# A change to a kernel

A Trainium2 kernel in raw Bass. Each change is traced through the code before it is run; then its result is given, and at the end why.

## The inputs

From the reference program:

~~~python
D_MODEL = 1024
BATCH = 1
SEQ = 256
DEPTH = 2
PLE_DIM = 256
D_FF = 2816
LN_EPS = 1e-5
DEEPNORM_ALPHA = (2 * DEPTH) ** 0.25
DEEPNORM_BETA = (8 * DEPTH) ** -0.25
MACARON_W = 0.5
RW_HEADS = 8
RW_HEAD = 64
RW_WIDTH = RW_HEADS * RW_HEAD
RW_DECAY_LORA = 64
RW_AAA_LORA = 64
RW_GATE_LORA = 160
RW_GN_EPS = 1e-5 * RW_HEAD
GLA_HEADS = 4
GLA_DK = 64
GLA_DV = 128
GLA_GATE_LORA = 16
GLA_GATE_NORM = 16.0
GLA_CHUNK = 64
GDN_HEADS = 4
GDN_DK = 128
GDN_DV = 128
GDN_CONV = 4
GDN_CHUNK = 64
HEAD_NORM_EPS = 1e-6
L2_EPS = 1e-6
N_BRANCH = 3
BRANCH_WIDTH = 512
RW_SPLITS = (RW_WIDTH, RW_WIDTH, RW_WIDTH, RW_DECAY_LORA, RW_AAA_LORA, RW_GATE_LORA)
GLA_SPLITS = (GLA_HEADS * GLA_DK, GLA_HEADS * GLA_DK, GLA_HEADS * GLA_DV, GLA_GATE_LORA, GLA_HEADS * GLA_DV)
GDN_QKV = GDN_HEADS * (2 * GDN_DK + GDN_DV)
GDN_SPLITS = (GDN_QKV, GDN_HEADS, GDN_HEADS, GDN_HEADS * GDN_DV)
RW_IN = sum(RW_SPLITS)
D_IN = sum(GROUP_SPLITS)
GRID_W = 64
CTX_LEN = 256
N_MIXERS = 2
def setup_inputs(seed=0):
    out = dict(first_inputs(seed))
    for name, value in second_inputs(seed + 1).items():
        if name != "x":
            out[name + "_2"] = value
    return out
def setup_inputs(seed=0):
    import zlib
    import numpy as np
    out = dict(_drawn_inputs(seed))
    spreads = {}
    factors = {'rw_w2': 8.0,
     'rw_a0': 8.0,
     'rw_a2': 3.638,
     'rw_k_k': 8.0,
     'rw_k_a': 8.0,
     'rw_r_k': 3.361,
     'rw_gn_g': 8.0,
     'rw_gn_b': 8.0,
     'gla_gk_w2': 8.0,
     'gla_norm_g': 8.0,
     'gdn_a_log': 3.57,
     'gdn_norm_g': 8.0,
     'ctx_2': 2.802,
     'norm_mix_w_2': 3.761,
     'attn_q_norm_2': 8.0,
     'attn_k_norm_2': 8.0,
     'hgrn_out_norm_2': 6.819,
     'norm_ffn_w_2': 3.311}
    for name, (base, spread) in spreads.items():
        noise = np.random.default_rng([zlib.crc32(name.encode()), seed]).standard_normal(out[name].shape)
        drawn = base * np.exp(spread * noise) if base else spread * noise
        out[name] = jnp.asarray(drawn.astype(out[name].dtype))
    for name, factor in factors.items():
        out[name] = (out[name] * factor).astype(out[name].dtype)
    return out
~~~

## The kernel

This version passes the check below. Parts that the changes do not touch are left out, as marked.

~~~python
from contextlib import ExitStack
import numpy as np
import concourse.bass as bass
from concourse import mybir
F32 = mybir.dt.float32
U32 = mybir.dt.uint32
ACT = mybir.ActivationFunctionType
ALU = mybir.AluOpType
AX = mybir.AxisListType
P = 128
D = 1024
KT = D // P
SEQ = 256
CTX = 256
DEPTH = 2
# ... lines 16 to 18 left out
ALPHA = (2 * DEPTH) ** 0.25
# ... lines 20 to 22 left out
PLE = 256
# ... lines 24 to 28 left out
class Side:
    def __init__(self, eng):
        self.e, self.raised, self.seen = eng, {}, {}
        self.wait_ge, self.sem_inc = eng.wait_ge, eng.sem_inc
    def up(self, sem, n=1):
        self.raised[sem.name] = self.raised.get(sem.name, 0) + n
        return n
    def sent(self, sem):
        return self.raised[sem.name]
    def due(self, sem, n=1):
        self.seen[sem.name] = self.seen.get(sem.name, 0) + n
        return self.seen[sem.name]
# ... lines 41 to 54 left out
def constants():
# ... lines 56 to 71 left out
    at, cols, n = {}, [], 0
    for name, m in parts.items():
        at[name] = (n, m.shape[1])
        cols.append(m.astype(np.float32))
        n += m.shape[1]
    at["causal2"] = (at["strictU"][0], 2 * P)
    return at, np.ascontiguousarray(np.concatenate(cols, 1))
CST_AT, CST = constants()
CST_COLS = CST.shape[1]
def two_blocks(nc, a, out):
    ctx = ExitStack()
    with ctx:
        def sb(name, shape, dt=F32):
            return ctx.enter_context(nc.sbuf_tensor(name, shape, dt))
        def sem(name):
            return ctx.enter_context(nc.semaphore(name))
        L_ready = sem("L_ready")
        PT_ready = sem("PT_ready")
        a_ready = sem("a_ready")
        act_bank_filled = sem("act_bank_filled")
# ... lines 92 to 97 stand in the diff
        block_used = sem("block_used")
        bonus_in_ready = sem("bonus_in_ready")
        brT_ready = sem("brT_ready")
# ... lines 101 to 122 left out
        dve_step = sem("dve_step")
# ... lines 124 to 149 left out
        ln_used = sem("ln_used")
# ... lines 151 to 205 left out
        x_turned = sem("x_turned")
# ... lines 207 to 216 left out
        hid_sums = sem("hid_sums")
# ... lines 218 to 221 left out
        x_sums = sem("x_sums")
# ... lines 223 to 229 left out
        xtok = sb("xtok", [P, 2, D])
        ctok = sb("ctok", [P, 2, D])
        xT = sb("xT", [P, KT, 512])
# ... lines 233 to 255 left out
        arena = sb("arena", [P, arena_cols])
        def at(off, *shape):
            n = int(np.prod(shape))
            assert off + n <= arena_cols, (off, shape, arena_cols)
            v = arena[:, off:off + n]
            if len(shape) == 2:
                v = v.rearrange("p (a b) -> p a b", a=shape[0])
            if len(shape) == 3:
                v = v.rearrange("p (a b c) -> p a b c", a=shape[0], b=shape[1])
            if len(shape) == 4:
                v = v.rearrange("p (a b c d) -> p a b c d", a=shape[0], b=shape[1], c=shape[2])
            return v
        hid = arena[:, 0:FT * 512]
        silu_buf = at(FT * 512, 2, 512)
        block = ctx.enter_context(nc.Block())
        def k_rows(w, c0, n):
            return w.rearrange("(k p) n -> p k n", p=P)[:, :, c0:c0 + n]
# ... lines 273 to 278 left out
        def sp_program(eng):
            sp = Side(eng)
            blocks = [0]
            def load(*parts):
                n = blocks[0]
                eng.wait_ge(block_used, sp.due(block_used))
                for k0, c0, src in parts:
# ... lines 286 to 289 left out
                    else:
                        dst = ring[:, n % RING, k0:k0 + kk, c0:c0 + w]
                    eng.dma_start(dst, src).then_inc(block_landed[n % RING], 16)
                blocks[0] += 1
                block_parts.append(len(parts))
            def ffn(w_gate, g0, w_up, u0, w_down, modulation=None, marks=(), seven=True):
                mine = []
# ... lines 297 to 306 stand in the diff
                        load((0, 0, k_rows(w_down, 512 * half, 512)[:, k0:min(k0 + 8, FT)]))
# ... lines 308 to 328 stand in the diff
                wide(W[l], GLA0, 1024)
                wide(W[l], GLA0 + 1040, 512)
                load((0, 0, k_rows(W[l], GLA0 + 1024, 16)), (0, 16, k_rows(W[l], GDN0 + 1536, 8)))
                wide(W[l], GDN0, 1536)
                wide(W[l], GDN0 + 1544, 512)
                for n in range(3):
                    wide(W[l], GATE0 + 1024 * n, 1024)
# ... lines 336 to 342 stand in the diff
                modulation(IN_TRANSITION[l][3])
        class Tensor(Side):
            def __init__(self, eng):
                super().__init__(eng)
                self.blocks = self.ada = self.ffns = 0
# ... lines 348 to 357 left out
            def block(self, parts=1):
                n = self.blocks % RING
                self.landed[n] = self.landed.get(n, 0) + 16 * parts
                self.wait_ge(block_landed[n], self.landed[n])
                self.blocks += 1
                return ring[:, n]
            def used(self):
                self.to_release += 1
        def pe_program(eng):
            pe = Tensor(eng)
# ... lines 368 to 371 left out
        def pe_turn_x(pe, tts, banks):
            for tt, src in tts:
# ... lines 374 to 382 left out
        def pe_T(pe, blk, banks, c0, widths, T=SEQ, x=None):
            x = xT if x is None else x
            per = 512 // T
            for g in range(0, len(widths), per):
# ... lines 387 to 389 left out
                for j, w in enumerate(mine):
                    for k in range(KT):
                        mm = pe.mm(bank[0:w, j * T:(j + 1) * T], blk[:, k, c0:c0 + w],
# ... lines 393 to 397 left out
                    c0 += w
        def pe_tok(pe, blk, banks, c0, w, lhs, tts=(0, 1), K=KT, start=True, last=True, opened=None):
            if opened is None:
                opened = []
                for _ in tts:
                    pe.wait_ge(banks.freed, banks.next_free())
                    opened.append(banks.free_bank())
            for tt, bank in zip(tts, opened):
                for k in range(K):
                    mm = pe.mm(bank[:, 0:w], lhs(k, tt), blk[:, k, c0:c0 + w], start and k == 0, last and k == K - 1)
# ... lines 408 to 412 left out
        def x_lhs(k, tt):
            return xT[:, k, tt * P:(tt + 1) * P]
        def hid_lhs(T):
            return lambda k, tt: hid[:, k * T + tt * P:k * T + (tt + 1) * P]
        def pe_ffn(pe, T, between):
            tts = tuple(range(T // P))
            pe.wait_ge(xT_ready, pe.due(xT_ready))
            for b in range(FT // 2):
                between(b)
                blk = pe.block(2)
# ... lines 423 to 425 left out
                pe.used()
            pe.wait_ge(hidden_ready, pe.due(hidden_ready))
            for half in range(2):
                opened = None
                for k0 in range(0, FT, 8):
                    n = min(8, FT - k0)
                    blk = pe.block()
                    lhs = hid_lhs(T)
                    opened = pe_tok(pe, blk, to_dve, 0, 512, lambda k, tt: lhs(k0 + k, tt), tts, n, k0 == 0,
                                    k0 + n == FT, opened)
                    pe.used()
        GROUPS = ((0, 4), (4, 8), (8, 11))
        DOWN_ORDER = (1, 2, 6, 5, 3, 4, 7)
        f_hid = at(0, 11, 2, SEQ)
        f_S = at(11 * 512, 3, 11, P)
        f_x = at(11 * 512 + 33 * P, 4, 4, P)
        f_c = at(11 * 512 + 33 * P + 2048, 4, 2, P)
        f_s = at(11 * 512 + 33 * P + 3072, 4, 256)
        f_sum = at(11 * 512 + 33 * P + 4096, 2, 512)
# ... lines 445 to 450 stand in the diff
        def down_parts(blk, n):
            w = blk[:, 0:2 * n].rearrange("p (k i) n -> p k i n", i=2)
# ... lines 453 to 458 left out
        def x_parts():
            return [[xT[:, 4 * i:4 * i + 4, P * m:P * m + P] for i in range(2)] for m in range(2)]
        def hid_parts(p0, p1):
            return [[f_hid[:, p0:p1, i, P * m:P * m + P] for i in range(2)] for m in range(2)]
        def pe_ffn7(pe, between, in_down=None):
# ... lines 464 to 467 left out
            A = x_parts()
            S1, S2, S3, S4 = (f_x[:, i] for i in range(4))
            for b in range(11):
# ... lines 471 to 473 left out
                blk = pe.block(2)
# ... lines 475 to 485 left out
                product(chain, B[0][0], A[0][0], True, True)
                if b:
                    pe.wait_ge(combined, 4 * (n - 1) + 3)
                product(single, B[1][0], A[0][1], True)
                pe.wait_ge(T_sums, 4 * (17 * f + b) + 1)
                if b == 0:
                    pe.wait_ge(x_sums, f + 1)
                product(pair, T1, S1, True)
                pe.wait_ge(products_kept, 4 * n + 1)
                pe.wait_ge(T_sums, 4 * (17 * f + b) + 2)
                product(chain, T2, S2)
                pe.wait_ge(combined, 4 * n + 1)
                pe.wait_ge(T_sums, 4 * (17 * f + b) + 3)
                product(single, T4, A[1][1], True)
                pe.wait_ge(products_kept, 4 * n + 2)
                product(pair, B[1][1], S4)
                pe.wait_ge(products_kept, 4 * n + 3)
                pe.wait_ge(T_sums, 4 * (17 * f + b) + 4)
                product(chain, B[0][1], S3)
                pe.used()
            for half in range(2):
# ... lines 507 to 510 left out
                for j, (p0, p1) in enumerate(GROUPS):
# ... lines 512 to 514 left out
                    blk = pe.block()
                    pe.wait_ge(hid_sums, 3 * f + j + 1)
                    H = hid_parts(p0, p1)
                    hS1, hS2, hS4 = (f_S[:, i, p0:p1] for i in range(3))
                    B = down_parts(blk, p1 - p0)
                    T1, T2, T4 = T_views(11 + 3 * half + j, p1 - p0)
                    operands = {1: (H[0][0], B[0][0]), 2: (H[0][1], B[1][0]), 6: (hS2, T2), 5: (hS1, T1),
                                3: (hS4, B[1][1]), 4: (H[1][1], T4), 7: (H[1][0], B[0][1])}
                    for i in DOWN_ORDER:
# ... lines 524 to 530 left out
                        which, c0 = place[i]
                        for k in range(p1 - p0):
                            mm = pe.mm(banks[which][:, c0:c0 + 256], x[:, k], w[:, k], j == k == 0 and c0 == 0,
                                       j == 2 and k == p1 - p0 - 1)
# ... lines 535 to 540 left out
                    pe.used()
# ... lines 542 to 578 left out
        def dve_T(dve, f, t):
# ... lines 580 to 585 left out
            else:
                p0, p1 = GROUPS[(t - 11) % 3]
                B = down_parts(ring[:, n % RING], p1 - p0)
                T1, T2, T4 = T_views(t, p1 - p0)
# ... lines 590 to 605 stand in the diff
            dve.ffns += 1
            def up_product(b):
                ins = v.tensor_tensor(f_hid[:, b].rearrange("p i (m t) -> p (i m) t", m=2), f_c[:, :, 0], f_c[:, :, 1],
# ... lines 609 to 618 stand in the diff
                ins.then_inc(combined, dve.up(combined))
                dve.wait_ge(combined, dve.sent(combined))
            for b in range(11):
                n = 11 * f + b
                single, pair = psum[2], psum[3]
                if b:
                    dve.wait_ge(quarter_silu, n)
                    up_product(b - 1)
# ... lines 627 to 646 stand in the diff
                banks = psum[0:4] if half else psum[4:8]
                dve.wait_ge(down_block, 4 * f + 2 * half + 1)
                dve_T(dve, f, 13 + 3 * half)
# ... lines 650 to 656 left out
                def add(out_, a_, b_, done=dve_step):
                    v.tensor_tensor(out_, a_, b_, ALU.add).then_inc(done, dve.up(done))
                    dve.wait_ge(done, dve.sent(done))
# ... lines 660 to 677 left out
        def act_turn_x(act, tts):
            for tt, _ in tts:
                for q in range(2):
                    act.wait_ge(to_act.filled, to_act.next_filled())
                    bank = to_act.filled_bank()
                    ins = act.e.copy(xT[:, 4 * q:4 * q + 4, tt * P:(tt + 1) * P],
# ... lines 684 to 686 left out
                act.sem_inc(x_turned, act.up(x_turned))
# ... lines 688 to 715 left out
        def dve_residual_norm(dve, scale, gated=None, early=None):
            v = nc.vector
            for half in range(2):
                for tt in range(2):
                    x = xtok[:, tt, half * 512:(half + 1) * 512]
# ... lines 721 to 732 left out
        def dve_tile_done(dve, half, tt):
            dve_half_stats(dve, xtok[:, tt, half * 512:(half + 1) * 512], tt, half)
            if half:
                dve_normalize(dve, xtok[:, tt], tt)
                dve.sem_inc(x_ready, dve.up(x_ready))
        def ffn_residual(dve, scale):
            def apply(half, tt, y, complete):
                x = xtok[:, tt, half * 512:(half + 1) * 512].rearrange("p (a n) -> p a n", a=2)
# ... lines 741 to 750 left out
        def dve_normalize(dve, x, tt):
# ... lines 752 to 758 left out
            v.reciprocal(small[:, 4:5], small[:, 3:4]).then_inc(dve_step, dve.up(dve_step))
            dve.wait_ge(dve_step, dve.sent(dve_step))
# ... lines 761 to 769 stand in the diff
                ins = v.scalar_tensor_tensor(out=x, in0=x, scalar=gain, in1=lnp[:, 0], op0=ALU.mult, op1=ALU.mult)
                ins.then_inc(dve_step, dve.up(dve_step))
                dve.wait_ge(dve_step, dve.sent(dve_step))
# ... lines 773 to 779 stand in the diff
            if (l, n) != (DEPTH - 1, 3):
                dve_ln_turn(dve, l, n, 1, 1)
        def dve_ffn_layer_norm(dve, l, n, early_rows, in_down=None):
            dve_ffn7(dve, ffn_residual(dve, 0.5), early_rows, in_down)
# ... lines 784 to 795 stand in the diff
                act.e.activation(small[:, 3:4], small[:, 2:3], ACT.Sqrt).then_inc(std_ready, act.up(std_ready))
                act.wait_ge(std_ready, act.sent(std_ready))
# ... lines 798 to 801 left out
        def act_ln_turn(act, l, n, tt, qs, between=None):
            for q in qs:
                act.wait_ge(to_act.filled, to_act.next_filled())
                bank = to_act.filled_bank()
                for k in range(4):
                    g, b = ln_gb(l, n, 4 * q + k)
                    ins = act.e.activation(xT[:, 4 * q + k, tt * P:(tt + 1) * P], bank[:, k * P:(k + 1) * P], ACT.Identity,
                                           scale=g, bias=b)
                    done = to_act.freed if k == 3 else act_step
                    ins.then_inc(done, act.up(done))
                    act.wait_ge(done, act.sent(done))
                    if between and q == 0 and k == 2:
                        between()
            act.sem_inc(x_turned, act.up(x_turned))
# ... lines 816 to 818 left out
        def dve_ln_turn(dve, l, n, tt, q):
            dve.wait_ge(to_dve.filled, to_dve.next_filled())
            bank = to_dve.filled_bank()
            for k in range(4):
                g, b = ln_gb(l, n, 4 * q + k)
                ins = nc.vector.tensor_scalar(xT[:, 4 * q + k, tt * P:(tt + 1) * P], bank[:, k * P:(k + 1) * P], g, b,
                                              ALU.mult, ALU.add)
                done = to_dve.freed if k == 3 else dve_step
                ins.then_inc(done, dve.up(done))
                dve.wait_ge(done, dve.sent(done))
            dve.sem_inc(xT_dve_ready, dve.up(xT_dve_ready))
        def act_transition(act, l, n):
# ... lines 831 to 834 left out
            if products:
                act_ada_product(act)
# ... lines 837 to 840 left out
            for _ in range(products - 1):
                act_ada_turn(act)
                act_ada_product(act)
            if products:
                act_ada_turn(act)
        def pe_transition(pe, l, n):
            pe_turn_x(pe, X2[:1], (to_act, to_act))
            products = IN_TRANSITION[l][n]
            if products:
                pe_ada_product(pe)
            pe_turn_x(pe, X2[1:], (to_act, to_dve))
            for _ in range(products - 1):
                pe_ada_turn(pe)
                pe_ada_product(pe)
            if products:
                pe_ada_turn(pe)
            pe.wait_ge(xT_dve_ready, pe.due(xT_dve_ready))
        X2 = [(0, xtok[:, 0]), (1, xtok[:, 1])]
        class Bump:
            def __init__(self, start):
                self.o = start
            def __call__(self, *shape):
                v = at(self.o, *shape)
# ... lines 864 to 882 left out
        def gate_at(tt, half):
            k = 4 * tt + 2 * half
            return xT[:, k:k + 2, SEQ:512]
        MU, W0, A0, KKR, KAR, RKR, GKB, CONV, NROWS = 0, 15, 19, 23, 27, 31, 35, 37, 85
        OMKA = 88
        def pool_mix(pool, l):
# ... lines 889 to 913 left out
            pool.wait_ge(ln_used, pool.due(ln_used))
# ... lines 915 to 932 left out
        AR = at(w.o, 4, 4, SEQ)
# ... lines 934 to 949 left out
        def pe_mix(pe, l):
# ... lines 951 to 956 left out
            blk = pe.block()
            pe_T(pe, blk, to_dve, 0, [P, P, 32])
            pe.used()
            for _ in range(3):
                blk = pe.block()
                pe_T(pe, blk, to_dve, 0, [P] * 4)
                pe.used()
# ... lines 964 to 980 left out
            blk = pe.block()
            pe_T(pe, blk, to_act, 0, [P] * 4)
            pe.used()
# ... lines 984 to 989 left out
            blk = pe.block()
# ... lines 991 to 1223 left out
        def dve_rwkv(dve):
# ... lines 1225 to 1232 left out
            for gi, group in enumerate(groups):
# ... lines 1234 to 1240 left out
                v.tensor_tensor(sq[0:n, 0:len(group), 1:SEQ], d3[:, :, 0:SEQ - 1], d3[:, :, 1:SEQ],
                                       ALU.subtract).then_inc(dve_step, dve.up(dve_step))
# ... lines 1243 to 1262 left out
            v.tensor_tensor(eLx[:], eL[:], sw[:], ALU.subtract).then_inc(L_ready, dve.up(L_ready))
# ... lines 1264 to 1669 left out
        def dve_gla(dve):
# ... lines 1671 to 1698 left out
            v.tensor_tensor(gkend.rearrange("p (n t) -> p n t", t=C), b3[:, :, C - 1:C].broadcast_to([P, 8, C]),
                                   b3, ALU.subtract).then_inc(gb_ready, dve.up(gb_ready))
# ... lines 1701 to 1870 left out
        def dve_conv(dve):
            v = nc.vector
            for t in range(12):
# ... lines 1874 to 1884 left out
                for s in (1, 2, 3):
                    ins = v.scalar_tensor_tensor(out=y[:, s:], in0=x[:, 0:SEQ - s], scalar=tap(3 - s), in1=y[:, s:],
                                                 op0=ALU.mult, op1=ALU.add)
                    done = conv_ready if s == 3 else dve_step
                    ins.then_inc(done, dve.up(done))
                    dve.wait_ge(done, dve.sent(done))
# ... lines 1891 to 1897 left out
        def dve_gdn(dve):
# ... lines 1899 to 1936 left out
            for tt in range(2):
# ... lines 1938 to 1945 left out
                ins = (v.tensor_tensor(ddec[:, tt], dG[:, tt].rearrange("p (h n) -> p h n", h=4),
                                             G_s[:, 4 * tt:4 * tt + 4].unsqueeze(2).broadcast_to([P, 4, P]), ALU.subtract))
# ... lines 1948 to 1951 left out
                for c in range(2):
                    r_ = slice(64 * c, 64 * c + 64)
                    end = dG[:, tt].rearrange("p (h n) -> p h n", h=4)[r_, :, 64 * c + 63]
                    ins = v.tensor_tensor(kend_s[r_, 4 * tt:4 * tt + 4], end, G_s[r_, 4 * tt:4 * tt + 4], ALU.subtract)
# ... lines 1956 to 2065 left out
        def pe_gdn(pe):
# ... lines 2067 to 2111 left out
            for tt in range(2):
                for c in range(2):
# ... lines 2114 to 2139 left out
                    for h in range(4):
                        s_ = slice(h * P, (h + 1) * P)
                        mm = pe.mm(bank[:, s_], dk_tok[r_, tt, s_], dX[r_, s_])
# ... lines 2143 to 2149 stand in the diff
        p_gate = pl(2, 2, 512)
        def pool_ple(pool, l):
            pool.e.dma_start(p_tok[:], a["p"][l, 0].rearrange("(t p) d -> p t d", p=P)).then_inc(p_landed, 16)
        def pe_ple(pe, between_halves=None):
# ... lines 2154 to 2156 left out
            for k in range(2):
                for tt in range(2):
                    o = k * SEQ + tt * P
                    mm = pe.turn(bank[:, o:o + P], p_tok[:, tt, k * P:(k + 1) * P])
# ... lines 2161 to 2163 left out
            blk = pe.block()
# ... lines 2165 to 2167 left out
            pe.used()
            pe.wait_ge(xT_ready, pe.due(xT_ready))
            for half in range(2):
                if half and between_halves:
                    between_halves()
                blk = pe.block()
                pe_tok(pe, blk, to_act, 0, 512, x_lhs)
                pe.used()
# ... lines 2176 to 2204 left out
        xn = [at(HID, 2, D), at(F_END, 2, D)]
# ... lines 2206 to 2210 left out
        stream_tok = (xtok, ctok)
        SH1, SC1, GT1, SH2, SC2, GT2 = range(6)
        ADA_BLOCKS = DEPTH * 6 * D // 512
        ada_rows = at(arena_cols - 2 * P, 2, P)
# ... lines 2215 to 2235 stand in the diff
            bank = to_act.free_bank()
            pe.turn(bank[:, 0:P], ada_rows[:, pe.ada % 2]).then_inc(to_act.filled, 1)
            pe.ada += 1
        def ffn_ada(marks, product, turn):
            def between(b):
                if b - 1 in marks:
                    turn()
# ... lines 2243 to 2254 stand in the diff
            bank = to_act.filled_bank()
            n = act.ada
            ins = act.e.copy(modp[:, 8 * n:8 * n + 8].rearrange("p (j s) -> p j s", s=2),
                             bank[:, 0:P].rearrange("p (j m) -> p j m", j=4)[:, :, 0:2])
            ins.then_inc(to_act.freed, act.up(to_act.freed))
            act.wait_ge(to_act.freed, act.sent(to_act.freed))
            act.ada += 1
# ... lines 2262 to 2286 left out
        def act_first_loads(act):
            act.e.dma_start(rows[0:8, :], a["c_2"][0].rearrange("(r p) -> r p", p=P)).then_inc(c_landed, 16)
            act.e.dma_start(rows[8:16, :], a["c_ctx_2"].rearrange("(r p) -> r p", p=P)).then_inc(c_landed, 16)
            act.e.dma_start(xtok[:], a["x"][0].rearrange("(t p) d -> p t d", p=P)).then_inc(x_landed, 16)
# ... lines 2291 to 2316 left out
        def act_norm_evict(act, l, which, streams):
            for s in streams:
                for q in range(4):
                    act.wait_ge(to_act.filled, to_act.next_filled())
                    bank = to_act.filled_bank()
                    for j in range(2):
                        kt = 2 * q + j
                        sh = mod[:, l, (SH1, SH2)[which] * KT + kt, s:s + 1]
                        ins = act.e.activation(xT[:, kt, s * SEQ:(s + 1) * SEQ], bank[:, j * SEQ:(j + 1) * SEQ],
# ... lines 2326 to 2362 left out
        def dve_gate_diagonals(dve, l, which, streams, diag):
            for i, (s, q) in enumerate(gate_groups(streams)):
                k0 = which * KT + 4 * q
                ins = nc.vector.tensor_tensor(
                    diag[:, i].rearrange("p (k n) -> p k n", k=4), ident.unsqueeze(1).broadcast_to([P, 4, P]),
                    mod[:, l, k0:k0 + 4, s:s + 1].broadcast_to([P, 4, P]), ALU.mult)
                ins.then_inc(diag_ready, dve.up(diag_ready))
                dve.wait_ge(diag_ready, dve.sent(diag_ready))
        def dve_gate_rows(dve, l, which, streams, diag):
            dve_gate_diagonals(dve, l, which, streams, diag)
# ... lines 2373 to 2386 left out
        def ffn_gated_residual(dve):
            v = nc.vector
            def apply(half, tt, y, complete):
                if half == tt == 0:
                    dve.wait_ge(gate_rows_ready, dve.due(gate_rows_ready))
                c_ = slice(half * 512, (half + 1) * 512)
                x = xtok[:, tt, c_]
                ins = v.tensor_tensor(gtmp7.rearrange("p (a n) -> p a n", a=2), y,
                                      lnp[:, 0, c_].rearrange("p (a n) -> p a n", a=2), ALU.mult)
                ins.then_inc(dve_step, dve.up(dve_step))
                dve.wait_ge(dve_step, dve.sent(dve_step))
                v.tensor_tensor(x, x, gtmp7, ALU.add).then_inc(dve_step, dve.up(dve_step))
                dve.wait_ge(dve_step, dve.sent(dve_step))
                if complete:
                    dve_half_stats(dve, x, tt, half)
            return apply
# ... lines 2403 to 2428 left out
        gtmp_row = at(HID + 4 * D, 512)
        diag = at(HID + 4 * D + 512, 4, 512)
        diag7 = at(F_END + 2048 + 512, 2, 512)
        gtmp7 = at(F_END + 2048 + 1536, 512)
# ... lines 2433 to 2439 left out
        qT = xT
        Pb = t(2, 2, 512)
        PT = t(2, 4, SEQ)
        asq = at(t.o, QKH * 64)
        rope_t = Pb[:].rearrange("p a b c -> p (a b c)")
        qkn = at(t.o + QKH * 64, 2, 64)
        am = at(t.o + QKH * 64 + P, 64)
        adiag = at(t.o + QKH * 64 + P + 64, 4, 512)
# ... lines 2448 to 2620 left out
        def dve_attention(dve):
# ... lines 2622 to 2626 left out
            for tt in QKV_ORDER:
# ... lines 2628 to 2649 left out
                if tt < 2:
# ... lines 2651 to 2667 left out
                    v.tensor_tensor(x1, tmp(0), tmp(1), ALU.subtract).then_inc(dve_step, dve.up(dve_step))
# ... lines 2669 to 2944 left out
        def dve_hgrn(dve):
# ... lines 2946 to 2948 left out
            for back in range(2):
# ... lines 2950 to 2968 left out
                if back:
                    v.tensor_tensor(Q3, F3, z[:, 1], ALU.subtract).then_inc(ctx_diff_ready, dve.up(ctx_diff_ready))
# ... lines 2971 to 2996 left out
                if back:
                    v.tensor_tensor(hQ.rearrange("p (n t) -> p n t", t=C), F4[:, :, C - 1:C].broadcast_to([P, n, C]),
                                           F4, ALU.subtract).then_inc(dve_step, dve.up(dve_step))
# ... lines 3000 to 3020 left out
                v.tensor_tensor(hkF.rearrange("p (n t) -> p n t", t=C), b4[:, :, end:end + 1].broadcast_to([P, n, C]),
                                       b4, ALU.subtract).then_inc(gb_ready, dve.up(gb_ready))
# ... lines 3023 to 3033 left out
                for i in range(4):
# ... lines 3035 to 3037 left out
                    for b_ in range(2):
                        o = ho[r_, tt, 512 * b_:512 * b_ + 512]
# ... lines 3040 to 3047 left out
                    for b_ in range(2):
                        dve.wait_ge(to_dve.filled, to_dve.next_filled())
                        bank = to_dve.filled_bank()
                        for j in range(4):
                            h = 4 * b_ + j
# ... lines 3053 to 3072 left out
        def second_loads(load, wide, ffn):
            wide(a["attn_w_qkv_2"][0], 0, 1536)
            wide(a["attn_w_o_2"][0], 0, D)
            ffn(a["ffn_w_in_2"][0], 0, a["ffn_w_in_2"][0], D_FF, a["ffn_w_out_2"][0], seven=False)
            w_ = a["hgrn_w_in_2"][0]
            for c0 in (2 * D, 4 * D, 0, 3 * D, D):
                wide(w_, c0, D)
            wide(a["hgrn_w_o_2"][0], 0, D)
            ffn(a["ffn_w_in_2"][1], 0, a["ffn_w_in_2"][1], D_FF, a["ffn_w_out_2"][1])
# ... lines 3082 to 3104 left out
        def second_pe(pe):
# ... lines 3106 to 3111 left out
            pe_ffn7(pe, gate_rows_at(lambda: pe_gate_rows(pe, (0,), diag7, to_act)))
# ... lines 3113 to 3124 left out
        def dve_parameters(dve):
# ... lines 3126 to 3141 left out
            v.tensor_tensor(lbc[:, 0:8], lbc[:, 0:8], m_, ALU.subtract).then_inc(dve_step, dve.up(dve_step))
            dve.wait_ge(dve_step, dve.sent(dve_step))
            ins = v.tensor_tensor(lbc[:, 8:16], lbc[:, 8:16], m_, ALU.subtract)
# ... lines 3145 to 3158 left out
            v.tensor_tensor(lb, lbc[:, 16:24], lbc[:, 24:32], ALU.subtract).then_inc(dve_step, dve.up(dve_step))
# ... lines 3160 to 3162 left out
        def second_dve(dve):
            v = nc.vector
            dve_norm_mod(dve, (0,))
            dve_attention(dve)
            dve_ffn(dve, 512, lambda: dve_gate_rows(dve, 0, GT2, (0, 1), diag))
            dve_gated_residual(dve, (0, 1), gtmp_row)
# ... lines 3169 to 3175 stand in the diff
                ins = v.scalar_tensor_tensor(out=xtok[:, tt], in0=xtok[:, tt], scalar=small[:, 4:5], in1=lnp[:, 1],
                                                    op0=ALU.mult, op1=ALU.mult)
# ... lines 3178 to 3190 left out
        def second_pool(pool):
            e = pool.e
            pool.wait_ge(ln_used, pool.due(ln_used))
# ... lines 3194 to 3200 left out
            e.dma_start(lnp[:, 1], a["final_norm_w_2"].rearrange("(a n) -> a n", a=1).broadcast_to([P, D])
                        ).then_inc(final_norm_landed, 16)
        def first_pe(pe):
# ... lines 3204 to 3210 stand in the diff
                pe_transition(pe, l, 0)
                pe_mix(pe, l)
                pe_transition(pe, l, 1)
                pe_ffn7(pe, ada[1], (lambda j: pe_parameters(pe, j)) if last else None)
# ... lines 3215 to 3217 left out
                    pe_transition(pe, l, 3)
        def first_act(act):
# ... lines 3220 to 3226 stand in the diff
                act_transition(act, l, 0)
                act_mix(act, l)
                act_transition(act, l, 1)
                act_ffn7(act, ada[1], (lambda: act_parameters(act)) if last else None)
# ... lines 3231 to 3238 left out
            act_std(act)
        def first_dve(dve):
# ... lines 3241 to 3253 stand in the diff
                dve_ffn_layer_norm(dve, l, 2, rows_after, (lambda: dve_parameters(dve)) if last else None)
                if last:
# ... lines 3256 to 3258 left out
                if last:
                    dve_ln_rows(dve, 1.0)
        def first_pool(pool):
# ... lines 3262 to 3266 left out
            for l in range(DEPTH):
                if l:
                    pool.wait_ge(ln_used, pool.due(ln_used))
                ln(l, 0)
                pool_mix(pool, l)
                for n in range(1, 4):
                    if n > 1:
                        pool.wait_ge(ln_used, pool.due(ln_used))
# ... lines 3275 to 3279 left out
        @block.sync
        def _(eng):
            sp_program(eng)
        @block.tensor
        def _(eng):
            pe_program(eng)
        @block.scalar
        def _(eng):
            act = Side(eng)
            act.silus = act.gates = act.ada = act.ada_rows = act.ffns = 0
# ... lines 3290 to 3294 left out
        @block.vector
        def _(eng):
            dve = Side(eng)
# ... lines 3298 to 3303 left out
        @block.gpsimd
        def _(eng):
            pool = Side(eng)
            first_pool(pool)
            second_pool(pool)
NAMES = ["x", "p", "ln_g", "ln_b", "ffn_w1", "ffn_w3", "ffn_w2", "w_in", "rw_mu", "rw_w0", "rw_w2", "rw_a0", "rw_a2",
         "rw_g2", "rw_k_k", "rw_k_a", "rw_r_k", "rw_gn_g", "rw_gn_b", "gla_gk_w2", "gla_gk_b", "gla_norm_g",
         "gdn_conv_w", "gdn_a_log", "gdn_dt_bias", "gdn_norm_g", "w_branch", "w_o", "ple_w_gate", "ple_w_proj", "c_2",
         "ctx_2", "c_ctx_2", "ada_w_2", "ada_b_2", "norm_mix_w_2", "norm_ffn_w_2", "attn_w_qkv_2", "attn_q_norm_2",
# ... lines 3313 to 3326 left out
~~~

## The check

Each version is built for the chip and then run in the instruction-level simulator with its race detector on. The run must end, and the outputs must be finite and agree with the reference within bounds. A version can fail by a data race, a semaphore race, a deadlock, NaN or inf, wrong values, a read of memory that it has not written, or a refusal by the build. The simulator fills memory that was never written with NaN and refuses most reads of bytes that still belong to an earlier tile.

## Change 1, to the kernel above

~~~diff
--- before.py
+++ after.py
@@ -92,6 +92,8 @@
         act_bank_freed = sem("act_bank_freed")
         act_step = sem("act_step")
         ada_ready = sem("ada_ready")
+        ada_used = sem("ada_used")
+        ada_landed = sem("ada_landed")
         ada_rows_ready = sem("ada_rows_ready")
         beta_ready = sem("beta_ready")
         bk_tok_ready = sem("bk_tok_ready")
@@ -297,10 +299,10 @@
                 if seven:
                     ffn_blocks.append(mine)
                 for b in range(FT // 2):
-                    if b in marks:
-                        modulation(1)
                     mine.append(blocks[0])
                     load((0, 0, k_rows(w_gate, g0 + 256 * b, 256)), (0, 256, k_rows(w_up, u0 + 256 * b, 256)))
+                    if b in marks:
+                        modulation()
                 for half in range(2):
                     for k0 in range(0, FT, 8):
                         mine.append(blocks[0])
@@ -308,21 +310,28 @@
             def wide(w, c0, n):
                 for c in range(c0, c0 + n, 512):
                     load((0, 0, k_rows(w, c, min(512, c0 + n - c))))
-            first_loads(load, wide, ffn)
+            first_loads(eng, load, wide, ffn)
             second_loads(load, wide, ffn)
             eng.wait_ge(result_ready, 2)
             eng.dma_start(out[0].rearrange("(t p) d -> p t d", p=P), xtok[:]).then_inc(result_stored, 16)
             eng.wait_ge(result_stored, 16)
         W = a["w_in"]
         RW0, GLA0, GDN0, GATE0 = 0, 1824, 3376, 5432
-        def first_loads(load, wide, ffn):
+        def first_loads(eng, load, wide, ffn):
             ada = iter([(n // 12, n % 12 * 512) for n in range(DEPTH * 6 * D // 512)])
+            homes = [0]
             def modulation(n):
                 for _ in range(n):
                     l2, c0 = next(ada)
                     wide(a["ada_w_2"][l2], c0, 512)
+            def modulation_at_home():
+                l2, c0 = next(ada)
+                if homes[0]:
+                    eng.wait_ge(ada_used, homes[0])
+                homes[0] += 1
+                eng.dma_start(f_ada[:], k_rows(a["ada_w_2"][l2], c0, 512)).then_inc(ada_landed, 16)
             for l in range(DEPTH):
-                ffn(a["ffn_w1"][l, 0], 0, a["ffn_w3"][l, 0], 0, a["ffn_w2"][l, 0], modulation, IN_FFN[0])
+                ffn(a["ffn_w1"][l, 0], 0, a["ffn_w3"][l, 0], 0, a["ffn_w2"][l, 0], modulation_at_home, IN_FFN[0])
                 modulation(IN_TRANSITION[l][0])
                 wide(W[l], 1536, 288)
                 wide(W[l], 0, 1536)
@@ -336,7 +345,7 @@
                     load((None, 0, k_rows(a["w_branch"][l, n], 0, 1024)))
                 wide(a["w_o"][l], 0, 1024)
                 modulation(IN_TRANSITION[l][1])
-                ffn(a["ffn_w1"][l, 1], 0, a["ffn_w3"][l, 1], 0, a["ffn_w2"][l, 1], modulation, IN_FFN[1])
+                ffn(a["ffn_w1"][l, 1], 0, a["ffn_w3"][l, 1], 0, a["ffn_w2"][l, 1], modulation_at_home, IN_FFN[1])
                 modulation(IN_TRANSITION[l][2])
                 load((None, 0, k_rows(a["ple_w_proj"][l], 0, 1024)))
                 wide(a["ple_w_gate"][l], 0, 1024)
@@ -445,6 +454,7 @@
         f_u = at(11 * 512 + 33 * P + 5120, 256)
         f_T = at(11 * 512 + 33 * P + 5376, 2, 3, 1024)
         F_END = 11 * 512 + 33 * P + 5376 + 6144
+        f_ada = at(F_END, 8, 512)
         def up_parts(blk):
             w = blk.rearrange("p k (m j n) -> p k m j n", m=2, j=2)
             return [[w[:, 4 * i:4 * i + 4, :, j] for j in range(2)] for i in range(2)]
@@ -590,16 +600,17 @@
             for out_, a_, b_ in ((T1, B[0][1], B[0][0]), (T2, B[1][1], T1), (T4, B[1][0], T2), (B[0][1], B[1][1], B[0][1])):
                 v.tensor_tensor(out_, a_, b_, ALU.subtract).then_inc(T_sums, dve.up(T_sums))
                 dve.wait_ge(T_sums, dve.sent(T_sums))
-        def dve_four_sums(dve, A, S1, S2, S3, S4, done):
-            v = nc.vector
-            for out_, a_, b_, op in ((S1, A[1][0], A[1][1], ALU.add), (S2, S1, A[0][0], ALU.subtract),
-                                     (S3, A[0][0], A[1][0], ALU.subtract), (S4, A[0][1], S2, ALU.subtract)):
-                v.tensor_tensor(out_, a_, b_, op).then_inc(dve_step, dve.up(dve_step))
-                dve.wait_ge(dve_step, dve.sent(dve_step))
-            dve.sem_inc(done, dve.up(done))
+        def four_sums(A, S1, S2, S3, S4):
+            return ((S1, A[1][0], A[1][1], ALU.add), (S2, S1, A[0][0], ALU.subtract),
+                    (S3, A[0][0], A[1][0], ALU.subtract), (S4, A[0][1], S2, ALU.subtract))
+        def dve_sum(dve, out_, a_, b_, op):
+            nc.vector.tensor_tensor(out_, a_, b_, op).then_inc(dve_step, dve.up(dve_step))
+            dve.wait_ge(dve_step, dve.sent(dve_step))
         def dve_x_sums(dve):
             dve.wait_ge(ffn_x_ready, dve.due(ffn_x_ready))
-            dve_four_sums(dve, x_parts(), f_x[:, 0], f_x[:, 1], f_x[:, 2], f_x[:, 3], x_sums)
+            for s in four_sums(x_parts(), f_x[:, 0], f_x[:, 1], f_x[:, 2], f_x[:, 3]):
+                dve_sum(dve, *s)
+            dve.sem_inc(x_sums, dve.up(x_sums))
         def dve_ffn7(dve, apply, early_rows=None, in_down=None, between=None):
             v = nc.vector
             f = dve.ffns
@@ -609,10 +620,12 @@
                                       ALU.mult)
                 ins.then_inc(hid_ready, dve.up(hid_ready))
                 dve.wait_ge(hid_ready, dve.sent(hid_ready))
-            def hidden_sums(j):
+            def hidden_sum(j, i):
                 p0, p1 = GROUPS[j]
                 H = hid_parts(p0, p1)
-                dve_four_sums(dve, H, f_S[:, 0, p0:p1], f_S[:, 1, p0:p1], H[1][0], f_S[:, 2, p0:p1], hid_sums)
+                dve_sum(dve, *four_sums(H, f_S[:, 0, p0:p1], f_S[:, 1, p0:p1], H[1][0], f_S[:, 2, p0:p1])[i])
+                if i == 3:
+                    dve.sem_inc(hid_sums, dve.up(hid_sums))
             def combine(q, kept, c):
                 out_ = f_c[:, q].rearrange("p m t -> p (m t)")
                 ins = v.tensor_tensor(out_, kept, c, ALU.add)
@@ -627,20 +640,22 @@
                 dve.wait_ge(products, 7 * n + 2)
                 dve.wait_ge(products_kept, 4 * n + 1)
                 combine(0, f_s[:, 0], single[:, 0:256])
-                if b == 0 and early_rows:
-                    early_rows()
                 dve_T(dve, f, b + 1)
-                if b in (4, 8):
-                    hidden_sums(b // 4 - 1)
                 dve.wait_ge(products, 7 * n + 6)
                 dve.wait_ge(products_kept, 4 * n + 3)
                 combine(2, f_s[:, 2], pair[:, 0:256])
                 dve.wait_ge(products_kept, 4 * n + 4)
                 combine(1, f_s[:, 3], single[:, 0:256])
                 combine(3, f_s[:, 3], f_s[:, 1])
+                if b < 2 and early_rows:
+                    early_rows(b)
+                if b >= 4:
+                    hidden_sum(b // 4 - 1, b % 4)
+            hidden_sum(1, 3)
             dve.wait_ge(quarter_silu, 11 * f + 11)
             up_product(10)
-            hidden_sums(2)
+            for i in range(4):
+                hidden_sum(2, i)
             dve_T(dve, f, 12)
             for half in range(2):
                 h = 2 * f + half
@@ -761,9 +776,9 @@
             ins = v.tensor_scalar(x, x, small[:, 0:1], small[:, 4:5], ALU.subtract, ALU.mult)
             ins.then_inc(dve_step, dve.up(dve_step))
             dve.wait_ge(dve_step, dve.sent(dve_step))
-        def dve_ln_rows(dve, gain):
+        def dve_ln_rows(dve, gain, tts=(0, 1)):
             v = nc.vector
-            for tt in range(2):
+            for tt in tts:
                 x = xtok[:, tt]
                 if gain != 1.0:
                     dve.wait_ge(x_turned, dve.due(x_turned))
@@ -773,7 +788,8 @@
                 ins = v.scalar_tensor_tensor(out=x, in0=lnp[:, 1], scalar=gain, in1=x, op0=ALU.mult, op1=ALU.add)
                 ins.then_inc(dve_step, dve.up(dve_step))
                 dve.wait_ge(dve_step, dve.sent(dve_step))
-            dve.sem_inc(ln_used, dve.up(ln_used))
+            if tts[-1]:
+                dve.sem_inc(ln_used, dve.up(ln_used))
         def dve_layer_norm(dve, l, n, scale, gated=None, early=None):
             dve.wait_ge(ln_landed, dve.due(ln_landed, 32))
             dve_residual_norm(dve, scale, gated, early)
@@ -784,12 +800,11 @@
             dve.wait_ge(ln_landed, dve.due(ln_landed, 32))
             dve_ln_turn(dve, l, n, 1, 1)
             dve_ln_rows(dve, ALPHA)
-        def dve_scale_x(dve):
-            for tt in range(2):
-                dve.wait_ge(x_turned, dve.due(x_turned))
-                ins = nc.vector.tensor_scalar(xtok[:, tt], xtok[:, tt], ALPHA, None, ALU.mult)
-                ins.then_inc(dve_step, dve.up(dve_step))
-                dve.wait_ge(dve_step, dve.sent(dve_step))
+        def dve_scale_x(dve, tt):
+            dve.wait_ge(x_turned, dve.due(x_turned))
+            ins = nc.vector.tensor_scalar(xtok[:, tt], xtok[:, tt], ALPHA, None, ALU.mult)
+            ins.then_inc(dve_step, dve.up(dve_step))
+            dve.wait_ge(dve_step, dve.sent(dve_step))
         def act_std(act, n=2):
             for _ in range(n):
                 act.wait_ge(var_ready, act.due(var_ready))
@@ -2143,7 +2158,7 @@
                         if h == 3:
                             mm.then_inc(to_dve.filled, 1)
             pe.wait_ge(state_ready, pe.due(state_ready))
-        p_tok = at(F_END + 2048, 2, PLE)
+        p_tok = xT[:, 0:2, SEQ:512]
         pl = Bump(11 * 512 + 33 * P)
         p_T = pl(2, SEQ)
         p_proj = pl(2, 2, 512)
@@ -2215,21 +2230,26 @@
         ln_rows = at(arena_cols - 3 * P, P)
         lb_rows = at(arena_cols - 3 * P, P)
         IN_TRANSITION = ((2, 0, 2, 0), (2, 0, 0, 0))
-        IN_FFN = ((1, 3, 5, 7, 9), (2, 4, 6, 8))
+        IN_FFN = ((3, 5, 7, 9, 10), (3, 5, 7, 9))
         assert sum(sum(n) for n in IN_TRANSITION) + DEPTH * sum(len(m) for m in IN_FFN) == ADA_BLOCKS
-        def pe_ada_product(pe):
-            blk = pe.block()
+        def pe_ada_product(pe, home=False):
+            if home:
+                pe.wait_ge(ada_landed, pe.due(ada_landed, 16))
+                blk = f_ada
+            else:
+                blk = pe.block()
             pe.wait_ge(to_act.freed, to_act.next_free())
             bank = to_act.free_bank()
             for k in range(KT):
                 for j in range(4):
                     mm = pe.mm(bank[32 * j:32 * j + 32, 0:P], c_wide[:, k], blk[:, k, j * P:(j + 1) * P],
                                k == 0, k == KT - 1)
-                    if k == j == 0:
+                    if k == j == 0 and not home:
                         pe.release(mm)
                     if k == KT - 1 and j == 3:
                         mm.then_inc(to_act.filled, 1)
-            pe.used()
+            if not home:
+                pe.used()
         def pe_ada_turn(pe):
             pe.wait_ge(ada_rows_ready, pe.due(ada_rows_ready))
             pe.wait_ge(to_act.freed, to_act.next_free())
@@ -2243,12 +2263,14 @@
                 if b in marks:
                     product()
             return between
-        def act_ada_product(act):
+        def act_ada_product(act, home=False):
             act.wait_ge(to_act.filled, to_act.next_filled())
             bank = to_act.filled_bank()
             act.e.copy(ada_rows[:, act.ada_rows % 2], bank[:, 0:P]).then_inc(to_act.freed, act.up(to_act.freed))
             act.wait_ge(to_act.freed, act.sent(to_act.freed))
             act.sem_inc(ada_rows_ready, act.up(ada_rows_ready))
+            if home:
+                act.sem_inc(ada_used, act.up(ada_used))
             act.ada_rows += 1
         def act_ada_turn(act):
             act.wait_ge(to_act.filled, to_act.next_filled())
@@ -3169,7 +3191,7 @@
             dve.sem_inc(lnp_free, dve.up(lnp_free))
             dve_hgrn(dve)
             dve_x_sums(dve)
-            dve_ffn7(dve, ffn_gated_residual(dve), lambda: dve_gate_diagonals(dve, 1, GT2, (0,), diag7))
+            dve_ffn7(dve, ffn_gated_residual(dve), lambda b: None if b else dve_gate_diagonals(dve, 1, GT2, (0,), diag7))
             dve.wait_ge(final_norm_landed, dve.due(final_norm_landed, 16))
             for tt in range(2):
                 dve_rstd(dve, tt)
@@ -3204,7 +3226,7 @@
             pe_turn_c(pe)
             pe_turn_x(pe, X2, (to_act, to_act))
             pe.wait_ge(c_cols_ready, pe.due(c_cols_ready))
-            ada = [ffn_ada(marks, lambda: pe_ada_product(pe), lambda: pe_ada_turn(pe)) for marks in IN_FFN]
+            ada = [ffn_ada(marks, lambda: pe_ada_product(pe, True), lambda: pe_ada_turn(pe)) for marks in IN_FFN]
             for l in range(DEPTH):
                 last = l == DEPTH - 1
                 pe_ffn7(pe, ada[0])
@@ -3220,7 +3242,7 @@
             act_turn_c(act)
             act_turn_x(act, X2)
             act.sem_inc(ffn_x_ready, act.up(ffn_x_ready))
-            ada = [ffn_ada(marks, lambda: act_ada_product(act), lambda: act_ada_turn(act)) for marks in IN_FFN]
+            ada = [ffn_ada(marks, lambda: act_ada_product(act, True), lambda: act_ada_turn(act)) for marks in IN_FFN]
             for l in range(DEPTH):
                 last = l == DEPTH - 1
                 act_ffn7(act, ada[0])
@@ -3241,13 +3263,13 @@
             dve.wait_ge(x_landed, dve.due(x_landed, 16))
             dve.sem_inc(x_ready, dve.up(x_ready))
             dve.sem_inc(x_ready, dve.up(x_ready))
-            rows_after = lambda: dve_scale_x(dve)
+            rows_after = lambda tt: dve_scale_x(dve, tt)
             dve_T(dve, 0, 0)
             for l in range(DEPTH):
                 last = l == DEPTH - 1
                 dve_x_sums(dve)
                 dve_ffn_layer_norm(dve, l, 0, rows_after)
-                rows_after = lambda: dve_ln_rows(dve, ALPHA)
+                rows_after = lambda tt: dve_ln_rows(dve, ALPHA, (tt,))
                 dve_mix(dve, l)
                 dve_layer_norm(dve, l, 1, 1.0, early=lambda: dve_T(dve, dve.ffns, 0))
                 dve_x_sums(dve)
~~~

### Trace

**Step 1. Inventory.**
- New semaphores `ada_used` and `ada_landed`.
- SP `ffn`: `modulation()` now follows `load` of block b.
- `modulation_at_home` DMAs 8x512 fp32 per partition into `f_ada`, outside the ring. Transitions keep `modulation(n)` in the ring.
- `f_ada = at(F_END, 8, 512)`.
- `dve_four_sums` is split into single sums. `early_rows(b)` moves after the combines and runs for b = 0 and 1.
- `dve_ln_rows` takes `tts`, and `dve_scale_x` takes `tt`.
- `p_tok` moves from `F_END + 2048` to `xT[:, 0:2, SEQ:512]`.
- `IN_FFN` becomes `(3,5,7,9,10)` and `(3,5,7,9)`.
- Ada product on PE and ACT gains `home`. The caller lambdas are adapted.

**Step 2. Space and shapes.** F_END = 5632 + 4224 + 5376 + 6144 = 21376. `f_ada` ends at 25472. `gtmp7` starts at F_END + 3584 and holds 512, so it also ends at 25472, and `at` already accepts that extent. Whether `ada_rows` at `arena_cols - 256` starts at or above 25472 depends on `arena_cols`, whose line is left out. `k_rows(..., c0, 512)` is [128, 8, 512], equal to `f_ada`. The slice `blk[:, k, j * P:(j + 1) * P]` works on it.

**Step 3. Does `f_ada` get overwritten while PE reads it?** The first DMA has no `ada_used` wait. The second waits for 1, the third for 2. ACT raises `ada_used` after waiting for `to_act.filled`, which is attached to the last matmul (k = 7, j = 3). Matmuls complete in program order, so all reads are over. PE waits for `ada_landed` 16, 32, 48. Only one such DMA is in flight, because the next is issued after the previous product, which itself waited for the full count. The Trainium skill's page on DMA says only the full increment means landed, and that with two DMAs in flight sharing a semaphore a wait for the first one's count can pass before that DMA has fully landed. The `ada_used` wait excludes that case.

**Step 4. Can SP and PE lock?** For mark 3, SP issues load 3, then the home DMA. PE's `between(3)` needs only that DMA. Load 3 needs an older slot released, and the release is attached to a matmul in a following block, as before. For mark 5, SP issues load 5 and waits for `ada_used` 1. PE reaches `between(3)` using loads 0 to 2. The wait closes, then load 6 follows. For marks 9 and 10, load 10 is issued, then SP waits for product 9. PE reached that with loads up to 8. The down blocks follow. In the next FFN the wait is for 5, already given by the five products. Home products skip `pe.block`, `release` and `used` together, so the ring counts stay balanced.

**Step 5. Older tenants of `f_ada`.** The mixer may use columns past F_END. The DMA of mark 3 in the second FFN follows the load of b = 3, hence follows a ring release RING blocks back. RING is on a left-out line. For RING up to 3 the released block belongs to the FFN itself. For 4 it is the last `w_o` block, whose matmuls are past the mixer. The later first mark (3, not 1 or 2) gives that distance. For a deeper ring the printed lines do not settle it.

**Step 6. `p_tok` in `xT`.** `x_parts` reads columns 0 to 255 only, and the turns write `tt * P` columns below 256. The new bytes are columns 256 to 511 of k = 0, 1. `gate_at(0, 0)` names exactly those bytes. Are the gates dead when Pool issues the DMA? The call of `pool_ple` is left out. Pool waits for `ln_used` before n = 2 and n = 3, and the row work that raises it after norm 1 runs in the second FFN, past the gates. If the call follows those waits, the order holds. The shape [128, 2, 256] fits the DMA and the transposes.

**Step 7. Row work.** At b = 0, `tts = (0,)`: one `x_turned` wait, `tts[-1]` is 0, no `ln_used`. At b = 1, `(1,)`: the second wait, then `ln_used` once. The totals equal the old ones. `dve_scale_x` also waits once per tile. The residual reads `xtok` only in the down phase. For the last FFN `None if b else ...` builds `diag7` once, after the combines of b = 0, which need only products of b = 0. PE needing the diagonals before those products would already have locked, since the old call also came after product 2. Direct users `dve_ln_rows(dve, 1.0)` keep both tiles.

**Step 8. Hidden sums.** b = 4 to 7 give j = 0, i = 0 to 3. Group 0 is hid 0 to 3, and `up_product(3)` precedes at b = 4. b = 8, 9, 10 give j = 1, i = 0, 1, 2, and `up_product(7)` precedes at b = 8. `hidden_sum(1, 3)` follows the loop. Group 2 follows `up_product(10)`. Each sum waits on `dve_step` before the next. S3 overwrites `H[1][0]` only after S1 and S2 read it, and S4 reads `H[0][1]` and S2. `hid_sums` rises once per group, matching PE's `3 * f + j + 1`.

**Step 9. Mark 10.** `ffn_ada` makes the product when `b in marks` and the turn when `b - 1 in marks`. Marks 3, 5, 7, 9 turn at 4, 6, 8, 10. Mark 10 needs `between(11)`, but the PE loop is `for b in range(11)`. Without a call at 11, the turn after product index 4 would fall to the transition: product 5 writes `ada_rows[1]`, turn 4 reads `ada_rows[0]`, still intact. A second missed turn in layer 1 would make the lag two, overwrite an unread row buffer, and leave two of the 24 `modp` groups unwritten. The old marks ended at 9 and 8, so they did not need that call. Four lines at the head of PE's `half` loop and most of `act_ffn7` are left out, so a call at 11 is neither shown nor excluded.

**Step 10. Bank of the late turn.** If that call exists, its `to_act` bank may be one of `psum[4:8]` used by down half 0. The old turn at b = 10 posed the same overlap shortly before. The guarding lines are left out, so this stays open.

**Step 11. Weighing.** Every printed handshake balances: `ada_landed` with `ada_used`, ring counts, `x_turned`, `ln_used` and `hid_sums`. The riskiest new access is the `f_ada` reload, closed by `eng.wait_ge(ada_used, homes[0])`. The main remaining risk is the turn after mark 10, whose absence would spoil the modulation values. No printed line establishes that failure, so the forecast leans to a pass.

Verdict before the run: it passes the check (chance of passing: 64 in 100).

### Result

The version failed with a data race.

~~~text
RaceCondition: Single-core race (core 0)
WRITE(arena) without proper synchronization with prior op READ(arena) which is PE instruction #4568, but this WRITE is only synchronized with PE instructions through #4559.
Prior Instruction I-6077 :  PE Matmult wait:S[act_bank_freed]>=135 out=[dt.float32@bank6_set:[[512, 128], [1, 128]]] in=[dt.float32@cst_set:[[2562, 128], [1, 128]], dt.float32@arena_set+25872:[[26128, 128], [1, 128]]] start_tensor_calc=True stop_tensor_calc=True is_transpose=True tile_size=(128, 128) tile_position=(0, 0)  update:S[act_bank_filled]++1
Current Instruction I-14108 : ACT TensorCopy wait:S[act_bank_filled]>=133 out=[dt.float32@arena_set+25872:[[26128, 128], [1, 128]]] in=[dt.float32@bank4_set:[[512, 128], [1, 128]]]  update:S[act_bank_freed]++1
~~~

## Trying a fix

Step 9 found this fault: mark 10 is never turned in the FFN, so in layer 1 the lag is two. ACT's product 18, waiting for `act_bank_filled` 133, rewrites `ada_rows[0]` while PE #4568, turn 16, reads it. #4559 ends the product; eight `xtok` transposes lie between.

~~~diff
--- before.py
+++ after.py
@@ -2231,5 +2231,5 @@
         lb_rows = at(arena_cols - 3 * P, P)
         IN_TRANSITION = ((2, 0, 2, 0), (2, 0, 0, 0))
-        IN_FFN = ((3, 5, 7, 9, 10), (3, 5, 7, 9))
+        IN_FFN = ((3, 5, 7, 8, 9), (3, 5, 7, 9))
         assert sum(sum(n) for n in IN_TRANSITION) + DEPTH * sum(len(m) for m in IN_FFN) == ADA_BLOCKS
         def pe_ada_product(pe, home=False):
~~~

The last mark is 9, so its turn falls at b = 10 and every FFN leaves no turn owed. Product n then follows turn n - 1 on PE. Five marks keep the total of 24, and SP, PE and ACT all read the same tuple. Marks 8 and 9 repeat the adjacent pattern of 9 and 10: the home load waits for product 8 before `between(9)`. An older or later tenant of `f_ada`, so far hidden, is the main remaining risk. Chance of passing: 82 in 100.

The patched version passed the check.

The pass bears out that the missing turn was the fault; the patched version was not run on a chip. The patch cures it, giving up only the late fifth mark. The forecast's "product 8" is mark 8's product, not number 8 of the count that gives product 18. The eight transposes rest partly on left-out lines of `pe_turn_x`. A call for b = 11 on PE and ACT was another place to mend.

## Why change 1 failed

Deciding rule: a wait for at least a count tells the turn that its row has been written, but does not hold back the next write of that row. That write must itself be ordered after the turn has read the row. Turn 16 waits for `ada_rows_ready` 17, which product 16 already meets. Before the change the marks ended at 9 and 8, so each product was turned before the loop ended.

A chip would be harmed: by the code, product 16's row can be overwritten unread or while being read, depending on timing, and whatever the timing two of the 24 `modp` groups never get their turn.

The trace in hindsight. Step 9 had the mechanism, but then supposed that an unprinted extra call might exist, and step 11 turned that into a pass. The old marks ended at 9, so nothing in the passing kernel called for such a call, and the printed sibling `pe_ffn` calls `between(b)` only inside its loop.

Carrying the counts to layer 1's transition would have put product 18 and turn 16 on the same row.

Step 11's "Every printed handshake balances" is false. Its list omits `ada_rows_ready`, whose waits fall behind by one per layer. Step 8 is wrong that S2 reads `H[1][0]`: S2 reads S1 and `H[0][0]`. The order of the sums is still right, since S1 and S3 itself are the readers of `H[1][0]`. Step 10 asked about the bank of a turn at 11 that does not take place. Step 2's open bound closes with the message: 26128 - 256 = 25872, above the 25472 where `f_ada` ends. The patched version, which keeps that placement, passed.

To carry over. When a list of marks drives a stage that runs one trip after each mark, check that the last mark plus one is still inside the loop. If it is not, carry the producer and consumer counts across all layers, compare their distance with the number of buffers (here two rows), and check that no turn is still owed at the end.
